# A change to a kernel

A Trainium2 kernel in raw Bass. Each change is traced through the code before it is run; then its result is given, and at the end why.

## The inputs

From the reference program:

~~~python
D_MODEL = 2048
BATCH = 1
SEQ = 256
DEPTH = 1
DEC_BATCH = 8
DEC_SEQ = 8
PAST_LEN = 2048
PAGE_SIZE = 128
SSM_WIDTH = 1024
SSM_GROUP_SIZE = 16
SSM_GROUPS = SSM_WIDTH // SSM_GROUP_SIZE
SSM_STATE = 64
DT_MIN = 0.001
DT_MAX = 0.1
HEAD_DIM = 128
HEADS_PER_GROUP = 4
WINDOWS = (128, 512, 2048)
DILATIONS = (1, 4, 16)
N_DIL_GROUPS = len(WINDOWS)
N_ATTN_HEADS = N_DIL_GROUPS * HEADS_PER_GROUP
QKV_WIDTH = N_ATTN_HEADS * HEAD_DIM
ATTN_OUT_WIDTH = HEADS_PER_GROUP * HEAD_DIM
ATTN_Q_BLOCK = 128
IN_SPLITS = (SSM_WIDTH, SSM_WIDTH + QKV_WIDTH, SSM_WIDTH + 2 * QKV_WIDTH,
             SSM_WIDTH + 3 * QKV_WIDTH, SSM_WIDTH + 3 * QKV_WIDTH + D_MODEL)
IN_WIDTH = SSM_WIDTH + 3 * QKV_WIDTH + 2 * D_MODEL
PEER_HEADS = 8
PEER_N_KEYS = 128
PEER_EXPERTS = PEER_N_KEYS ** 2
PEER_TOPK = 16
PEER_HALF_DIM = 128
PEER_QUERY_DIM = 2 * PEER_HALF_DIM
PEER_TOKEN_BLOCK = 128
DEEPNORM_ALPHA = (2.0 * DEPTH) ** 0.25
DEEPNORM_BETA = (8.0 * DEPTH) ** -0.25
LN_EPS = 1e-5
~~~

The reference program's inputs, by name, type and shape:

~~~text
x_prompt: float32 [1, 256, 2048]
x_sample: float32 [8, 8, 2048]
cache_kv_w128: float32 [8, 128, 2, 4, 128]
cache_kv_w512: float32 [8, 512, 2, 4, 128]
cache_kv_w2048: float32 [8, 2048, 2, 4, 128]
state_ssm: float32 [8, 64, 64, 2]
w_in: float32 [2048, 9728]
ssm_log_dt: float32 [64]
ssm_a_re: float32 [64, 64]
ssm_a_im: float32 [64, 64]
ssm_b_re: float32 [64, 64, 16]
ssm_b_im: float32 [64, 64, 16]
ssm_c_re: float32 [64, 16, 64]
ssm_c_im: float32 [64, 16, 64]
ssm_d: float32 [1024]
ssm_w_glu: float32 [1024, 1024]
w_branch_ssm: float32 [1024, 2048]
w_branch_attn: float32 [512, 2048]
w_out: float32 [2048, 2048]
ln1_g: float32 [2048]
ln1_b: float32 [2048]
peer_w_q: float32 [2048, 2048]
peer_sub_keys_1: float32 [128, 128]
peer_sub_keys_2: float32 [128, 128]
peer_u: float32 [16384, 2048]
peer_v: float32 [16384, 2048]
ln2_g: float32 [2048]
ln2_b: float32 [2048]
~~~

## The kernel

This version passes the check below. Parts that the changes do not touch are left out, as marked.

~~~python
from contextlib import ExitStack, contextmanager
import numpy as np
import concourse.bass as bass
from concourse import mybir
F32 = mybir.dt.float32
I32 = mybir.dt.int32
U32 = mybir.dt.uint32
ALU = mybir.AluOpType
ACT = mybir.ActivationFunctionType
AX = mybir.AxisListType
P = 128
D = 2048
KT = D // P
SEQ = 256
NB, NS = 8, 8
SAMPLE = NB * NS
T = SEQ + SAMPLE
PT = SEQ // P
HALF = D // 2
WS = 1024
QUADS = WS // P
STILES = 64 * 64 // P
PER_QUAD = STILES // QUADS
NFIN = 1 + NB
HD = 128
NG, NJ = 3, 4
WINDOWS, DILS = (128, 512, 2048), (1, 4, 16)
NHEAD = NG * NJ
QKV_TILES = 3 * NHEAD
CLASSES = (1, 4, NS)
CBLK = sum(CLASSES)
PAIRS = NJ // 2
LANES = 4
SPLIT = 5
CPARTS = ((0, 4), (4, 7), (7, 10), (10, CBLK))
CRING = len(CPARTS)
CSTEPS = NB // 2
CACHE_W = LANES * 4 * P
SUBS = 2 * len(CPARTS) * CSTEPS
FAR = 1.0e30
PH, PK, PTOP = 8, 128, 16
EXPERTS = PH * PTOP
HEADS = PT * PH
H_DVE = 3
H_ACT = KT - H_DVE
PAIRED = PH // 2
EA = PAIRED * PTOP
LAG = 2
AHEAD = 24
ROWS = HEADS * PTOP
DIAGS = 4
URING, VRING = 4, 8
VA = 4
ALPHA = 2.0 ** 0.25
EPS = 1e-5
NEG = -3.0e38
ROUND = 1.5 * 2.0 ** 23
TWO_PI_HI = 6.28125
TWO_PI_LO = 2.0 * float(np.pi) - TWO_PI_HI
PI_SAFE = 3.1415925
RING = 4
WSLOT = KT * P
PER_HEAD = 3 * NG
N_PRE = 8
N_SSM = N_PRE + 3 * QUADS
SSM_ORDER = [("u", 0)]
for _q in range(QUADS):
    SSM_ORDER += [("head", 2 * _q)] + ([("u", _q + 1)] if _q + 1 < QUADS else []) + [("head", 2 * _q + 1)]
SSM_AT = {t: n for n, t in enumerate(SSM_ORDER)}
assert N_PRE + len(SSM_ORDER) == N_SSM
FILL = 4
O_FILL = N_PRE + 2 * QUADS
N_X = QUADS + QKV_TILES
N_GLU = N_X + QUADS // 2
A_GS, A_GA, A_BS = 0, KT, 2 * KT
A_BA = A_BS + QUADS
A_OUT = A_BA + NJ
A_Q = A_OUT + KT
A_ALL = A_Q + KT
N_B = N_GLU + A_ALL
N_MERGE = N_B + 3 * KT
N_OUT = N_MERGE + KT
N_ALL = N_OUT + KT
assert N_GLU % RING == 0 and A_ALL % RING == 0
_R, _U = list(range(RING)), list(range(RING, 2 * RING))
HOME = (_U[:2] + _R) * 5 + _U[:2]
HOME += _U[2:] + _R + _U[:2] + _R
HOME += (_U + _R) * ((A_ALL - A_OUT) // (2 * RING))
assert len(HOME) == A_ALL and HOME[-RING:] == _R
BEFORE = [max((b for b in range(c) if HOME[b] == HOME[c]), default=None) for c in range(A_ALL)]
TURN = [HOME[:c].count(HOME[c]) + (N_GLU // RING if HOME[c] < RING else 0) + 1 for c in range(A_ALL)]
RING_USES = N_GLU // RING + HOME.count(0)
assert all(HOME.count(k) == HOME.count(0) for k in _R)
LAST_IN = [max(c for c in range(A_ALL) if HOME[c] == k) for k in range(2 * RING)]
SLOTS_B = 2 * KT
A_PRE = 6
QPARTS = KT // 2
A_DOTS = [4] * 4 + [3] * 12 + [2] * 3 + [0] * 13
# ... lines 99 to 105 stand in the diff
assert U_TO[-1] == EA and V_WIDE < V_TO[-1] + N_ADDS <= EA
assert min(i for i in range(SLOTS_B) if V_TO[i] > V_WIDE) > min(i for i in range(SLOTS_B) if U_TO[i] == EA)
LATE = 6
TOP_1, TOP_2 = 4, 16
HEAD_DOTTED = [next(i for i in range(SLOTS_B) if U_TO[i] >= (h + 1) * PTOP) for h in range(PAIRED)]
assert all(V_TO[i] <= PTOP * sum(d < i for d in HEAD_DOTTED) for i in range(SLOTS_B))
FILLS = N_X - N_SSM
HEAD_EVAC = [max(N_SSM, N_SSM - O_FILL + PER_HEAD * (j + 1)) for j in range(NJ)]
assert HEAD_EVAC[PAIRS - 1] == N_SSM and HEAD_EVAC[-1] == N_X
SLOTS = 12
assert FILLS == SLOTS
GATES_AT = {0: (0,), 1: (1,), 3: (2,), 5: (3,), 6: (4,), 7: (5,), 8: (6, 7)}
class Chain:
    def __init__(self, eng, sem):
        self.eng, self.sem, self.done, self.base, self.i, self.per = eng, sem, 0, 0, None, 0
    def link(self, ins):
        self.done += 1
        ins.then_inc(self.sem, 1)
        if self.i is None:
            self.eng.wait_ge(self.sem, self.done)
        else:
            self.eng.wait_ge(self.sem, self.i * self.per + self.done)
    @contextmanager
    def loop(self, steps, per):
        base = self.done
        with self.eng.Fori(0, steps) as i:
            self.i, self.per = i, per
            yield i
        assert self.done - base == per, (self.done - base, per)
        self.i, self.done = None, base + steps * per
class Region:
    def __init__(self, arena, lo, hi):
        self.arena, self.at, self.hi = arena, lo, hi
    def take(self, *shape):
        n = int(np.prod(shape))
        lo = self.at
        self.at += n + n % 2
        assert self.at <= self.hi, (self.at, self.hi, shape)
        v = self.arena[:, lo:lo + n]
        if len(shape) > 1:
            c = "abcd"[:len(shape)]
            v = v.rearrange(f"p ({' '.join(c)}) -> p {' '.join(c)}", **dict(zip(c[1:], shape[1:])))
        return v
def spread(ap, dim, n):
    shape = list(ap.shape)
    return ap.unsqueeze(dim).to_broadcast(shape[:dim] + [n] + shape[dim:])
def layer_kernel(nc, A, O):
    with ExitStack() as ctx:
        COLS = 53200
        arena = ctx.enter_context(nc.sbuf_tensor("arena", [P, COLS], F32))
        ps = ctx.enter_context(nc.psum_tensor("ps", [P, 8, 512], F32))
        def sem(name):
            return ctx.enter_context(nc.semaphore(name))
        r = Region(arena, 0, COLS)
        xT = r.take(KT, T)
        ring = r.take(RING, WSLOT)
        ident = r.take(P)
        lo_qkv = r.at
        qkv = r.take(QKV_TILES, T)
        lo_g = r.at
        gT = r.take(QUADS, T)
        lo_a = r.at
        r = Region(arena, lo_a, COLS)
        rot = r.take(2, STILES, SEQ)
        hi_rot = r.at
        mag = r.take(STILES)
        fre_z, fim_z = (r.take(STILES + PER_QUAD) for _ in range(2))
        fre, fim = fre_z[:, 0:STILES], fim_z[:, 0:STILES]
        h0m = r.take(STILES, 2, NB)
        rotx = r.take(2, 2, T)
        magx = r.take(2, T)
        mask = r.take(T)
        lo_m = r.at
        m1 = r.take(2, T)
        m2 = r.take(2, T)
        gw = r.take(2, T)
        hs = r.take(2, 2, T)
        hi_m = r.at
        uq = r.take(2, T)
        ypre = r.take(T)
        braw = r.take(2, P)
        craw = r.take(2, P)
        bbq = r.take(2, P)
        btq = r.take(2, P)
        ccq = r.take(2, P)
        dskip = r.take(QUADS)
        lo_fin = COLS - STILES * 2 * NFIN
        assert r.at <= lo_fin
        fin = Region(arena, lo_fin, COLS).take(STILES, 2, NFIN)
        r = Region(arena, lo_qkv + 8 * T, lo_g)
        half = r.take(2, STILES, SEQ // 2)
        r = Region(arena, lo_m, hi_m)
        s_h0 = r.take(STILES, 2, NB)
        s_dt, s_are, s_aim, s_x, s_n, s_r, s_u, s_sin, s_cos, s_br, s_bi, s_den, s_p, s_q = (
            r.take(STILES) for _ in range(14))
        r = Region(arena, lo_a, hi_rot)
        cache = r.take(CRING, CACHE_W)
        lo_qz = r.at
        qz0 = [r.take(NB * 40) for _ in range(2)]
        qz1 = [r.take(NB * 136) for _ in range(2)]
        qz2 = [r.take(SAMPLE * 33) for _ in range(2)]
        hi_qz = r.at
        pt0 = r.take(NG, P)
        pt1 = r.take(NG * PT, P)
        r = Region(arena, hi_rot, COLS)
        so = r.take(QUADS, T)
        dist = r.take(NG, SEQ)
        dist_c = r.take(NG, P)
        dist_n = r.take(NG, SAMPLE)
        slopes = r.take(NJ, NG)
        slopes_s = r.take(PAIRS, NG)
        vtok = r.take(PT, NG, P)
        vnew = r.take(NG, P)
        s0 = r.take(NG, P)
        sc = r.take(NG, P)
        sn = r.take(NG, SAMPLE)
        scn = arena[:, r.at - NG * (P + SAMPLE):r.at]
        st = r.take(3, 4)
        sig = r.take(2, T)
        s1 = r.take(NG, SEQ)
        ptc = r.take(NG, P)
        ptn = r.take(NG, SAMPLE)
        osamp = r.take(P)
        assert r.at <= lo_fin
        def at(lo, *shape):
            return Region(arena, lo, COLS).take(*shape)
        segs = [lo_qkv + (PER_HEAD * j + 1) * T for j in range(NJ)]
        ub = [at(lo, D) for lo in segs]
        diag = at(segs[0] + D, DIAGS, P)
        qh = at(segs[1] + D, 2, SEQ)
        r = Region(arena, segs[2] + D, segs[2] + 8 * T)
        k12 = r.take(2, PK)
        adiag = r.take(P)
        joined = r.take(P)
        r = Region(arena, segs[3] + D, segs[3] + 8 * T)
        pairs = r.take(SAMPLE)
        onesm = r.take(P)
        iota = r.take(PTOP)
        ln1 = r.take(2, KT)
        lo_v = lo_a
        lo_acc = lo_v + (VA - 1) * D
        lo_h = lo_acc + D
        lo_m = lo_h + D
        lo_gg = lo_m + 2 * D
        assert lo_gg + D == hi_rot
        vb = [at(lo_g, D)] + [at(lo_v + k * D, D) for k in range(VA - 1)] + [
            at(lo_m, D), at(lo_m + D, D), at(0, D), at(D, D)]
        acc_a, htok_a = at(lo_acc, D), at(lo_h, D)
        def v_in_u(e):
            return e >= V_WIDE and (e - V_WIDE) // URING % 2 == 0
        def v_home(e):
            return (ub if v_in_u(e) else vb)[e % VA]
        U_EXTRA = sum(v_in_u(e) for e in range(EA)) // URING
        r = Region(arena, lo_v, lo_acc)
        y_a, h_a = r.take(HALF), r.take(HALF)
        hT_a = r.take(KT, SAMPLE)
        q_a = r.take(HALF)
        qT_a = r.take(2 * PAIRED, P)
        x_a = r.take(HALF)
        r = Region(arena, lo_acc, lo_m)
        sig_a = r.take(2, HALF)
        prod_a = r.take(2, HALF)
        r = Region(arena, lo_m, lo_gg)
        m_a = r.take(HALF)
        mT_a = r.take(KT, SAMPLE)
        g1_a, b1_a = r.take(HALF), r.take(HALF)
        mT = at(lo_m, KT, SEQ)
        sq = mT
        yt, yt_a = at(2 * D, D), at(3 * D, HALF)
        g2, b2 = at(lo_acc, D), at(lo_h, D)
        r = Region(arena, (VRING - VA) * D, lo_qkv)
        ln2_rows, one_row = r.take(2 * D)[0:1], r.take(P)[0:1]
        r = Region(arena, lo_gg, hi_rot)
        gsg = r.take(2, 2, SEQ)
        gp = r.take(2, 2, SEQ)
        htok = [at(hi_rot, D), at(lo_gg, D)]
        lo_sx = hi_rot + QUADS * T
        sx = at(lo_sx, PT, 2 * PH, PK)
        sx_a = at(lo_sx, 2 * PAIRED, PK)
        rest = at(lo_sx, HALF)
        r = Region(arena, lo_sx + HALF, lo_sx + D)
        var, rv, rs, nt = (r.take(SEQ) for _ in range(4))
        r = Region(arena, lo_sx + PT * 2 * PH * PK, COLS)
        v16 = r.take(2, PTOP)
        i16 = r.take(2, PTOP)
        if16 = r.take(2, PTOP)
        t16 = r.take(PTOP)
        p16 = r.take(PTOP)
        ab = r.take(2, PTOP)
        abf = r.take(2, PTOP)
        e12 = r.take(2, PTOP)
        gsum = r.take(PAIRED)
        gsum_b, ginv = r.take(HEADS), r.take(1)
        oh = r.take(2, PTOP, PTOP)
        cand = r.take(PTOP, PTOP)
        sc2 = r.take(2, PK)
        eidx = r.take(PT, EXPERTS)
        gate = r.take(PT, EXPERTS)
        idxs = r.take(2, 2, 8)
        act_ = r.take(2 * PTOP)
        gel = r.take(HEADS, PTOP)
        wgt = r.take(PTOP)
        eidx_a, gate_a, act_a, gel_a, wgt_a = (r.take(EA) for _ in range(5))
        bns = r.take(4, 6)
        bna = r.take(2)
        bnx = r.take(2)
        lnr = r.take(4)
        wsem = [sem(f"weights_{k}") for k in range(RING)]
        csem = wsem + [sem(f"chunks_{k}") for k in range(RING)]
        chunk_at = [ring[:, k, :] for k in range(RING)] + ub
        first_stored = sem("first_heads_stored")
        used = sem("tile_multiplied")
        evac = sem("tile_evacuated")
        x_in = [sem(f"x_in_{c}") for c in range(4)]
        small_in = sem("ssm_small_in")
        dvc, poc = sem("dve_chain"), sem("pool_chain")
        su_dt, su_trig, su_rot, su_act = sem("dt"), sem("trig"), sem("tables"), sem("setup_act")
        su_arg = sem("trig_args")
        idx_ready = sem("expert_indices")
        b_in, c_in = sem("b_in"), sem("c_in")
        bb_ready, bt_done, bt_ready = sem("b_scaled"), sem("b_transposed"), sem("b_staged")
        cc_ready = sem("c_staged")
        bu_ready, bu_free = sem("bu_ready"), sem("bu_free")
        rotx_ready, magx_ready = sem("rotx_ready"), sem("magx_ready")
        h_ready, y_done, fin_done = sem("h_ready"), sem("y_done"), sem("final_copied")
        ypre_ready, g_ready = sem("ypre_ready"), sem("gelu_ready")
        stored = sem("outputs_stored")
        sig_ready, so_ready, glu_done = sem("glu_sigmoid"), sem("s5_out"), sem("glu_multiplied")
        att_in = sem("attention_constants")
        cache_in = [sem(f"cache_in_{k}") for k in range(CRING)]
        cache_used = sem("cache_used")
        qz_zero, qs_ready, qz_ready = sem("qz_zero"), sem("qs"), sem("qz")
        vt_done, vt_ready = sem("v_transposed"), sem("v_token_major")
        sc0_done, sc1_done = sem("scores_0"), sem("scores_1")
        mx, ex = sem("softmax_max"), sem("softmax_exp")
        p_ready = sem("probabilities")
        pt_done, pt_ready = sem("p_transposed"), sem("p_staged")
        o_done, o_ready = sem("attended"), sem("attention_out")
        os_ready = sem("sample_attention_staged")
        sg_ready, merged = sem("gates_sigmoid"), sem("merged")
        ln_in = sem("ln1_in")
        resid, mean_done, cent, sq_ready, var_done = (
            sem("residual"), sem("mean"), sem("centred"), sem("squared"), sem("variance"))
        rv_ready, rs_ready, nrm, h_done = sem("rv"), sem("rsqrt"), sem("normed"), sem("h_feature")
        h_rest = sem("h_last_features")
        qh_ready, psc_done, sx_ready = sem("query_staged"), sem("subkey_scores"), sem("scores_out")
        a_in, a_sig, a_m = sem("sample_in"), sem("sample_gates"), sem("sample_merged")
        a_t, a_tr, a_h, packed = (
            sem("sample_transposed"), sem("sample_staged"), sem("sample_h"), sem("sample_h_packed"))
        a_q, a_sxd, a_sx = sem("sample_queries"), sem("sample_subkeys"), sem("sample_scores")
        stat_in, stat_done = sem("half_statistics"), sem("statistics_joined")
        a_sq, a_rt = sem("sample_variance"), sem("sample_rsqrt")
        a_idx, a_gelu, a_summed = sem("sample_indices"), sem("sample_gelu"), sem("sample_summed")
        ua_used, va_used, a_f, ya_ready = (
            sem("sample_u_used"), sem("sample_v_used"), sem("sample_f"), sem("sample_y"))
        ht_done, ht_ready = sem("h_transposed"), sem("h_token_major")
        peer_in = sem("peer_small_in")
        gd_ready, ge_ready = sem("gate_diff"), sem("gate_exp")
        usem = [sem(f"u_rows_{k}") for k in range(URING)]
        vsem = [sem(f"v_rows_{k}") for k in range(VRING)]
# ... lines 366 to 377 left out
        def _(sp):
# ... lines 379 to 393 left out
            for n in range(RING, N_PRE):
                sp.wait_ge(used, n - RING + 1)
# ... lines 396 to 401 left out
            for m, (kind, x) in enumerate(SSM_ORDER):
                sp.wait_ge(used, N_PRE + m - RING + 1)
# ... lines 404 to 413 left out
            for n in range(N_SSM, N_SSM + RING - 1):
                sp.wait_ge(used, n - RING + 1)
# ... lines 416 to 424 left out
            for n in range(N_SSM + RING - 1, N_GLU):
                sp.wait_ge(used, n - RING + 1)
# ... lines 427 to 432 left out
            def chunks(lo, hi):
                for c in range(lo, hi):
                    k = HOME[c]
                    if BEFORE[c] is not None:
                        sp.wait_ge(used, N_GLU + BEFORE[c] + 1)
                    elif k < RING:
                        sp.wait_ge(used, N_GLU - RING + k + 1)
# ... lines 440 to 446 left out
            def stream(lo, hi):
                assert (hi - lo) % RING == 0 and lo % RING == 0
                with sp.Fori(0, (hi - lo) // RING) as i:
                    for k in range(RING):
                        sp.wait_ge(used, i * RING + (lo - RING + k + 1))
# ... lines 452 to 464 left out
            for hh in range(2):
                for c in range(2):
                    sp.dma_start(htok_a[hh * SAMPLE:(hh + 1) * SAMPLE, c * HALF:(c + 1) * HALF],
                                 h_a[c * SAMPLE:(c + 1) * SAMPLE, :]).then_inc(packed, 16)
            chunks(A_Q + 2 * RING, A_ALL)
            for n in range(N_B, N_MERGE):
                sp.wait_ge(used, n - RING + 1)
# ... lines 472 to 476 left out
            stream(N_OUT + RING, N_ALL)
            sp.wait_ge(used, N_ALL)
            sp.dma_start(ln2_rows, A["ln2"]).then_inc(l2_in, 16)
            sp.wait_ge(ya_ready, 1)
            for c in range(2):
                sp.dma_start(O["y"][SEQ:T, c * HALF:(c + 1) * HALF],
                             yt_a[c * SAMPLE:(c + 1) * SAMPLE, :]).then_inc(y_out, 16)
            for a in range(PT):
                for c in range(2):
                    sp.wait_ge(y_ready, 2 * a + c + 1)
                    sp.dma_start(O["y"][a * P:(a + 1) * P, c * HALF:(c + 1) * HALF],
                                 yt[:, c * HALF:(c + 1) * HALF]).then_inc(y_out, 16)
            sp.wait_ge(y_out, (2 + 2 * PT) * 16)
        @block.tensor
        def _(pe):
            for s, n in ((y_done, 2), (psc_done, 2), (v_used2, VRING), (bt_done, 1), (bu_ready, 1)):
# ... lines 493 to 497 left out
            for n in range(N_PRE):
# ... lines 499 to 506 left out
                ins.then_inc(used, 1)
            def tile(kind, x, parts=(0, 1)):
# ... lines 509 to 516 left out
                if 1 in parts:
                    ins.then_inc(used, 1)
# ... lines 519 to 563 left out
            def heads_tile(f, parts=(0, 1)):
# ... lines 565 to 570 left out
                if 1 in parts:
                    ins.then_inc(used, 1)
            def gate_tile(m):
# ... lines 574 to 582 left out
                matmuls(ps[:, 7, 0:T], lambda t: s[:, t, :], lambda t: gT[:, t, :],
                        QUADS).then_inc(used if m % 2 else glu_done, 1)
# ... lines 585 to 590 left out
            def values_transposed(p, hh):
# ... lines 592 to 597 left out
                for a in range(PT):
# ... lines 599 to 623 left out
            def window(lane, b, g, c):
                hh, half = lane // 2, lane % 2
                z, wide, at = ((qz0, 160, 32 * b), (qz1, 544, 128 * b + 32 * c), (qz2, 1056, 32 * (NS * b + c)))[g]
                return z[hh][:, half * wide + at:half * wide + at + 32]
            def cached(p, n, lo):
# ... lines 629 to 632 left out
                for blk in range(c0, c1):
                    g = 0 if blk == 0 else 1 if blk < SPLIT else 2
                    c = blk - (0, 1, SPLIT)[g]
                    at = lo + (g * P if lo == 0 else 0)
                    for lane in range(LANES):
                        ins = pe.matmul(ps[32 * lane:32 * lane + 32, 6, at:at + P], window(lane, b, g, c),
# ... lines 639 to 647 left out
            def probabilities_transposed(p, hh):
# ... lines 649 to 654 left out
                for g in range(NG):
                    for a in range(PT):
                        t = g * PT + a
# ... lines 658 to 660 left out
            def attended(p, hh):
# ... lines 662 to 666 left out
                for t in range(NG * PT):
                    ins = pe.matmul(ps[:, 0, P:SEQ], vtok[:, t % PT, t // PT, :], pt1[:, t, :],
                                    start=False, stop=(t == NG * PT - 1), skip_group_check=True)
# ... lines 670 to 688 left out
            def halves(bank, lhs, chunk, first):
                for b in range(2):
                    for c in range(2):
                        ins = pe.matmul(ps[c * SAMPLE:(c + 1) * SAMPLE, bank + b, :], lhs,
                                        chunk[:, c * HALF + b * 512:c * HALF + (b + 1) * 512],
                                        start=first, stop=True, skip_group_check=True)
                return ins
            def sample_product(n, steps, bank, lhs, first=0):
                for t in range(first, steps):
                    k = HOME[n + t]
                    pe.wait_ge(csem[k], 16 * TURN[n + t])
                    halves(bank, lhs(t), chunk_at[k], t == 0).then_inc(used, 1)
# ... lines 701 to 764 left out
            def query_chunk(t):
                b, k = t // QPARTS, HOME[A_Q + t]
                pe.wait_ge(csem[k], 16 * TURN[A_Q + t])
                for kk in range(2):
                    row = 2 * (t % QPARTS) + kk
                    for c in range(2):
                        at = (2 * kk + c) * 512
                        ins = pe.matmul(ps[c * SAMPLE:(c + 1) * SAMPLE, 6 + b, :], hT_a[:, row, :],
                                        chunk_at[k][:, at:at + 512], start=(row == 0), stop=True, skip_group_check=True)
                ins.then_inc(used, 1)
# ... lines 775 to 795 left out
            def merge_tile(i, k):
                p = 4 * (k % 2)
                def at(t):
                    n = 3 * k + t
                    pe.wait_ge(wsem[n % RING], i * (3 * 16) + 16 * (RING_USES + n // RING + 1))
                    return slot(n % RING)
                s = at(0)
                pe.wait_ge(merged, i * 4 + (k + 1))
                matmuls(ps[:, p, 0:SEQ], lambda t: s[:, t, :], lambda t: xT[:, t, 0:SEQ], KT).then_inc(used, 1)
                s = at(1)
                matmuls(ps[:, p + 1, 0:SEQ], lambda t: s[:, t, :], lambda t: xT[:, t, 0:SEQ], KT).then_inc(used, 1)
                s = at(2)
                matmuls(ps[:, p + 2, 0:SEQ], lambda t: s[:, t, :], lambda t: so[:, t, 0:SEQ], QUADS)
                matmuls(ps[:, p + 3, 0:SEQ], lambda t: s[:, QUADS + t, :], lambda t: qkv[:, PER_HEAD * t, 0:SEQ],
                        NJ).then_inc(used, 1)
# ... lines 811 to 819 left out
            for t in range(KT):
# ... lines 821 to 823 left out
                matmuls(ps[:, k, 0:SEQ], lambda u: slot(k)[:, u, :], lambda u: mT[:, u, :], KT).then_inc(used, 1)
# ... lines 825 to 834 left out
            def h_turned(q):
                for a in range(PT):
                    n = PT * q + a
# ... lines 838 to 842 left out
                    ins.then_inc(ht_done, 1)
# ... lines 844 to 848 left out
            def subkey_scores(i, k):
# ... lines 850 to 852 left out
                for a in range(PT):
                    ins = pe.matmul(ps[:, 2 + p, a * PK:(a + 1) * PK], qh[:, p, a * P:(a + 1) * P],
                                    k12[:, p, :], start=(a == 0), stop=(a == PT - 1), skip_group_check=True)
                ins.then_inc(psc_done, 1)
            def query_tile(k):
                pe.wait_ge(wsem[k % RING], 16 * (RING_USES + (N_OUT - N_B + k) // RING + 1))
                pe.wait_ge(qh_ready, k + 1)
                matmuls(ps[:, k % 2, 0:SEQ], lambda t: slot(k % RING)[:, t, :], lambda t: xT[:, t, 0:SEQ],
                        KT).then_inc(used, 1)
# ... lines 862 to 870 left out
            pe.wait_ge(ht_ready, 4 * PT)
# ... lines 872 to 874 left out
            for a in range(PT):
# ... lines 876 to 884 left out
                if a == 0:
                    pe.wait_ge(l2_in, 16)
                    pe.wait_ge(one_set, 1)
                    for q in range(8):
                        if q >= 2:
                            pe.wait_ge(l2_ready, q - 1)
                        pe.matmul(ps[:, 6 + q % 2, :], one_row, ln2_rows[:, q * 512:(q + 1) * 512],
                                  start=True, stop=True).then_inc(l2_spread, 1)
                def head(h, first, blocks):
                    for e in range(PTOP):
                        n = first + e
                        v = e % VRING
                        pe.wait_ge(vsem[v], h * (16 * PTOP // VRING) + (16 * (n // VRING + 1) + (16 * (EA // VA - U_EXTRA) if v < VA else 0)))
# ... lines 898 to 910 left out
                else:
# ... lines 912 to 915 left out
                    pe.wait_ge(quarter_used, VRING + LAG * PTOP)
# ... lines 917 to 921 left out
        def _(act):
# ... lines 923 to 933 left out
            for n in range(N_PRE):
                act.wait_ge(used, n + 1)
# ... lines 936 to 946 left out
            def stage_u(q):
                act.wait_ge(used, N_PRE + SSM_AT["u", q] + 1)
                act.wait_ge(ypre_ready, q)
                evacuate(uq[:, q % 2], SSM_AT["u", q] % 2)
            def stage_head(x):
                m = SSM_AT["head", x]
                act.wait_ge(used, N_PRE + m + 1)
# ... lines 954 to 977 left out
            def heads_tile(f):
                act.wait_ge(used, N_SSM + f + 1)
                evacuate(qkv[:, O_FILL + f, :], 7)
            def gate_tile(m):
                if m % 2 == 0:
                    act.wait_ge(glu_done, m // 2 + 1)
                else:
                    act.wait_ge(used, N_X + m // 2 + 1)
# ... lines 986 to 998 left out
            def stage_values(p, hh):
# ... lines 1000 to 1002 left out
                act.activation(vtok.rearrange("p a g d -> p a (g d)"), ps[:, 0:PT, 0:NG * P], ACT.Copy)
# ... lines 1004 to 1055 left out
            for g in range(2):
                act.wait_ge(used, N_GLU + (A_GA, A_BS)[g])
# ... lines 1058 to 1072 left out
            for b in range(2):
                act.wait_ge(used, N_GLU + A_Q + (b + 1) * QPARTS)
# ... lines 1075 to 1085 left out
            for i in range(KT):
                act.wait_ge(used, N_B + 3 * i + 2)
# ... lines 1088 to 1108 left out
            def stage_h(q):
                for a in range(PT):
                    n = PT * q + a
                    act.wait_ge(ht_done, n + 1)
# ... lines 1113 to 1115 left out
            for k in range(KT):
                p = k % 2
                act.wait_ge(used, N_OUT + k + 1)
# ... lines 1119 to 1121 left out
                act.activation(sx[:, :, k, :],
                               ps[:, 2 + p, 0:PT * PK].rearrange("p (a k) -> p a k", a=PT), ACT.Copy).then_inc(sx_ready, 1)
# ... lines 1124 to 1127 left out
            def head_gelu(h):
# ... lines 1129 to 1131 left out
                act.wait_ge(u_used, (h + 1) * PTOP + URING)
# ... lines 1133 to 1151 left out
        def _(pool):
# ... lines 1153 to 1185 left out
                    m, k = p * SUBS + n, n % CRING
                    if m >= CRING:
                        pool.wait_ge(cache_used, m - CRING + 1)
                    src = A[f"cache_{k}"][m // CRING]
                    pool.dma_start(cache[:, k, 0:src.shape[1]], src).then_inc(cache_in[k], 16)
            pool.wait_ge(fin_done, STILES + 2)
            caches(0, 0, 2)
            pool.wait_ge(att_in, 5 * 16)
            caches(0, 2, CRING)
            pool.wait_ge(qz_zero, 1)
            for p in range(PAIRS):
                for hh in range(2):
                    j = 2 * p + hh
                    pool.wait_ge(qs_ready, j + 1)
                    if p:
                        pool.wait_ge(cache_used, p * SUBS)
                    ins = spread_sample(hh, *(qkv[:, j * PER_HEAD + g, SEQ:T] for g in range(NG)))
                ins.then_inc(qz_ready, 1)
                caches(p, CRING, SUBS // 2 + CRING)
                pool.wait_ge(pt_ready, 5 * p + 5)
                for hh in range(2):
                    ins = spread_sample(hh, *(ptc[:, g, hh * SAMPLE:(hh + 1) * SAMPLE] for g in range(NG)))
                ins.then_inc(qz_ready, 1)
                caches(p, SUBS // 2 + CRING, SUBS)
                if p + 1 < PAIRS:
                    caches(p + 1, 0, CRING)
            def v_landed(e):
                return (usem if v_in_u(e) else vsem)[e % VA]
            def sample_rows(table, e, buf, sem_):
                off = bass.IndirectOffsetOnAxis(eidx_a[:, e:e + 1].bitcast(I32), 0)
                pool.indirect_dma_start(buf, None, A[table], off).then_inc(sem_, 16)
            def sample_u(e):
                pool.wait_ge(a_idx, e // PTOP + 1)
                if e >= URING:
                    pool.wait_ge(ua_used, e - URING + 1)
                sample_rows("peer_u", e, ub[e % URING], usem[e % URING])
            def sample_v(e):
                if e == 0:
                    pool.wait_ge(a_sx, 2)
                if e < V_WIDE:
                    if e >= VA:
                        pool.wait_ge(va_used, e - VA + 1)
                elif e < V_WIDE + URING:
                    pool.wait_ge(ua_used, EA)
                else:
                    pool.wait_ge(va_used, e - VA - URING + 1)
                sample_rows("peer_v", e, v_home(e), v_landed(e))
            pool.wait_ge(first_stored, PAIRS * 16)
            pool.wait_ge(stored, (NJ - PAIRS + 1) * 16)
            for k in range(URING):
                pool.wait_ge(used, N_GLU + LAST_IN[RING + k] + 1)
            for e in range(A_PRE + URING):
                sample_u(e)
            for e in range(VA):
                sample_v(e)
            for i in range(SLOTS_B):
                for e in range(max(A_PRE + URING, U_FROM[i]), U_TO[i]):
                    sample_u(e)
                for e in range(max(VA, V_FROM[i]), V_TO[i]):
                    sample_v(e)
            columns = eidx.rearrange("p a e -> p (a e)")
            def prompt_rows(table, n, buf, sem_):
                off = bass.IndirectOffsetOnAxis(columns[:, n:n + 1].bitcast(I32), 0)
                pool.indirect_dma_start(buf, None, A[table], off).then_inc(sem_, 16)
            def u_row(n):
                if n % PTOP == 0:
                    pool.wait_ge(idx_ready, n // PTOP + 1)
                pool.wait_ge(u_used, n + 1)
                prompt_rows("peer_u", n, ub[n % URING], usem[n % URING])
            def v_row(n):
                pool.wait_ge(v_used2, n + 1)
                last = n - (HEADS - LAG) * PTOP
                if last >= VRING:
                    pool.wait_ge(quarter_used, last + 1)
                prompt_rows("peer_v", n, vb[n % VRING], vsem[n % VRING])
            for e in range(V_TO[-1], EA):
                sample_v(e)
            for n in range(URING):
                pool.wait_ge(va_used, EA - 2 * URING + n + 1)
                u_row(n)
# ... lines 1266 to 1282 stand in the diff
                if n >= VRING:
                    v_row(n)
        @block.vector
        def _(dve):
            for s, n in ((bu_free, 2), (h_ready, 2), (merged, 2), (resid, RING), (u_used, URING),
                         (ypre_ready, 1), (dg_ready, 1)):
                dve.sem_inc(s, n)
            chain = Chain(dve, dvc)
            link = chain.link
            TT, TS, STT = dve.tensor_tensor, dve.tensor_scalar, dve.scalar_tensor_tensor
            dve.wait_ge(su_dt, 1)
            TT(s_u, s_are, s_dt, ALU.mult).then_inc(su_arg, 1)
            link(TT(s_x, s_aim, s_dt, ALU.mult))
            link(TS(s_n, s_x, 1.0 / (2.0 * float(np.pi)), ROUND, ALU.mult, ALU.add))
            link(TS(s_n, s_n, -ROUND, None, ALU.add))
            link(STT(s_r, s_n, -TWO_PI_HI, s_x, ALU.mult, ALU.add))
            link(STT(s_r, s_n, -TWO_PI_LO, s_r, ALU.mult, ALU.add))
            link(TS(s_r, s_r, PI_SAFE, -PI_SAFE, ALU.min, ALU.max))
            link(STT(s_p, s_r, -1.0, s_r, ALU.mult, ALU.max))
            TS(s_p, s_p, -1.0, float(np.pi) / 2, ALU.mult, ALU.add).then_inc(su_arg, 1)
            dve.memset(fre_z[:, STILES:], 0.0)
            dve.memset(fim_z[:, STILES:], 0.0)
            link(TT(s_den, s_are, s_are, ALU.mult))
            link(TT(s_q, s_aim, s_aim, ALU.mult))
            link(TT(s_den, s_den, s_q, ALU.add))
            link(dve.reciprocal(s_den, s_den))
            dve.wait_ge(su_act, 1)
            link(TT(h0m.rearrange("p s c b -> p s (c b)"), s_h0.rearrange("p s c b -> p s (c b)"),
                    spread(mag, 2, 2 * NB), ALU.mult))
            dve.wait_ge(su_trig, 1)
            TT(s_br, mag, s_cos, ALU.mult)
            link(TT(s_bi, mag, s_sin, ALU.mult))
            link(TS(s_br, s_br, -1.0, None, ALU.add))
            TT(fre, s_br, s_are, ALU.mult)
            TT(fim, s_bi, s_are, ALU.mult)
            TT(s_q, s_bi, s_aim, ALU.mult)
            link(TT(s_n, s_br, s_aim, ALU.mult))
            TT(fre, fre, s_q, ALU.add)
            link(TT(fim, fim, s_n, ALU.subtract))
            TT(fre, fre, s_den, ALU.mult)
            link(TT(fim, fim, s_den, ALU.mult))
            dve.tensor_copy(rot[:, 0, :, 0], s_cos)
            link(dve.tensor_copy(rot[:, 1, :, 0], s_sin))
            n = 1
            while n < SEQ:
                c, s = rot[:, 0, :, 0:n], rot[:, 1, :, 0:n]
                cn = rot[:, 0, :, n - 1:n].to_broadcast([P, STILES, n])
                sn_ = rot[:, 1, :, n - 1:n].to_broadcast([P, STILES, n])
                a_, b_ = half[:, 0, :, 0:n], half[:, 1, :, 0:n]
                TT(a_, c, cn, ALU.mult)
                link(TT(b_, s, sn_, ALU.mult))
                link(TT(rot[:, 0, :, n:2 * n], a_, b_, ALU.subtract))
                TT(a_, c, sn_, ALU.mult)
                link(TT(b_, s, cn, ALU.mult))
                link(TT(rot[:, 1, :, n:2 * n], a_, b_, ALU.add))
                n *= 2
            dve.sem_inc(su_rot, 1)
            def states(i, j):
                p = j % 2
                s = i * PER_QUAD + j
                bu = ps[:, 2 + 2 * p:4 + 2 * p, 0:T]
                cos, sin = spread(rotx[:, p, 0, :], 1, 2), spread(rotx[:, p, 1, :], 1, 2)
                dve.wait_ge(bu_ready, i * PER_QUAD + (j + 2))
                dve.wait_ge(rotx_ready, i * PER_QUAD + (j + 1))
                dve.wait_ge(h_ready, i * PER_QUAD + (j + 2))
                TT(m1, bu, cos, ALU.mult)
                TT(m2, bu, sin, ALU.mult).then_inc(bu_free, 1)
                dve.wait_ge(bu_free, i * PER_QUAD + (j + 3))
                TT(gw[:, 0, :], m1[:, 0, :], m2[:, 1, :], ALU.add)
                link(TT(gw[:, 1, :], m1[:, 1, :], m2[:, 0, :], ALU.subtract))
                starts = gw[:, :, SEQ:T:NS]
                link(TT(starts, starts, h0m[:, s], ALU.add))
                dve.wait_ge(magx_ready, i * PER_QUAD + (j + 1))
                for c in range(2):
                    ins = dve.tensor_tensor_scan(m1[:, c, :], magx[:, p, :], gw[:, c, :], 0.0, ALU.mult, ALU.add)
                link(ins)
                TT(m2, m1, cos, ALU.mult)
                link(TT(gw, m1, sin, ALU.mult))
                dve.wait_ge(y_done, i * PER_QUAD + (j + 1))
                dve.wait_ge(fin_done, i * PER_QUAD + (j + 1))
# ... lines 1363 to 1393 left out
            dve.memset(arena[:, lo_qz:hi_qz], 0.0).then_inc(qz_zero, 1)
# ... lines 1395 to 1481 left out
            dve.wait_ge(used, N_GLU + A_OUT)
# ... lines 1483 to 1486 left out
            dve.wait_ge(used, N_GLU + A_Q)
# ... lines 1488 to 1543 left out
            def sample_dot(e):
                k = e % URING
                if e == 0:
                    dve.wait_ge(packed, 4 * 16)
                dve.wait_ge(usem[k], 16 * (e // URING + 1))
                dve.tensor_tensor_reduce(ub[k], ub[k], htok_a, 1.0, 0.0, ALU.mult, ALU.add,
                                         act_a[:, e:e + 1]).then_inc(ua_used, 1)
            def sample_add(e):
# ... lines 1552 to 1555 left out
                k = e % VA
                if v_in_u(e):
                    dve.wait_ge(usem[k], 16 * (EA // URING + (e - V_WIDE) // (2 * URING) + 1))
                elif e >= V_WIDE:
                    dve.wait_ge(vsem[k], 16 * (V_WIDE // VA + (e - V_WIDE) // (2 * VA) + 1))
                else:
                    dve.wait_ge(vsem[k], 16 * (e // VA + 1))
# ... lines 1563 to 1583 left out
            for i in range(KT):
                p = i % 2
                dve.wait_ge(sg_ready, i + 1)
                dve.wait_ge(used, N_B + 3 * i + 3)
# ... lines 1588 to 1590 left out
            for i in range(KT):
                dve.wait_ge(used, N_MERGE + i + 1)
# ... lines 1593 to 1616 left out
            def dot(n):
                k = n % URING
                if n % PTOP == 0 and n >= 2 * PTOP:
                    dve.wait_ge(gelu_ready, n // PTOP - 1)
                dve.wait_ge(usem[k], 16 * ((EA + n) // URING + U_EXTRA + 1))
# ... lines 1622 to 1630 left out
            def diagonal(n):
                dve.wait_ge(v_used2, n + 1 + VRING - DIAGS)
                e = n % PTOP
                TS(diag[:, n % DIAGS, :], ident, wgt[:, e:e + 1], None, ALU.mult).then_inc(dg_ready, 1)
            def add_quarter(n):
                v, e = n % VRING, n % PTOP
                dve.wait_ge(vsem[v], 16 * (n // VRING + 1) + (16 * (EA // VA - U_EXTRA) if v < VA else 0))
                dve.wait_ge(quarter_used, n - (HEADS - LAG) * PTOP + VRING)
                lo = 512 if n < ROWS - PTOP else 0
                STT(rest[:, lo:], vb[v][:, HALF + lo:], wgt[:, e:e + 1], rest[:, lo:], ALU.mult,
# ... lines 1641 to 1649 left out
            dve.wait_ge(ht_ready, 4 * PT)
# ... lines 1651 to 1654 left out
            for n in range(TOP_1, TOP_2):
# ... lines 1656 to 1658 left out
            for n in range(TOP_2, AHEAD):
                dot(n)
            dve.wait_ge(sx_ready, KT + 2)
            dve.memset(one_row, 1.0).then_inc(one_set, 1)
            def second_norm(a):
                f = ps[:, 4 * a:4 * a + 4, :]
                dve.wait_ge(v_used2, VRING + EXPERTS * (a + 1))
# ... lines 1666 to 1674 left out
                y4, g4 = (v.rearrange("p (q n) -> p q n", q=4) for v in (yt, g2))
# ... lines 1676 to 1678 left out
                for c in range(2):
                    one = slice(c * HALF, (c + 1) * HALF)
                    STT(yt[:, one], yt[:, one], lnr[:, 1:2], b2[:, one], ALU.mult, ALU.add).then_inc(y_ready, 1)
            sample_f = ps[:, 4:6, :]
            for h in range(HEADS):
# ... lines 1684 to 1686 left out
                if h == HEADS - LAG:
                    dve.wait_ge(idx_ready, HEADS)
                    dve.memset(rest, 0.0).then_inc(quarter_used, VRING)
                if h > HEADS - LAG:
                    dve.wait_ge(quarter_used, (h - (HEADS - LAG)) * PTOP + VRING)
                weights(h)
                for e in range(PTOP):
# ... lines 1694 to 1701 left out
                    if h == PH - 1 and e == 4:
                        dve.wait_ge(l2_ready, 8)
                        half_norm(2, sample_f, [(slice(c * SAMPLE, (c + 1) * SAMPLE), *(
                            v[:, c * HALF:(c + 1) * HALF] for v in (g2, b2))) for c in range(2)],
                            6, yt_a).then_inc(ya_ready, 1)
# ... lines 1707 to 1713 left out
def constants():
# ... lines 1715 to 1734 left out
    return {
        "ident": np.eye(P, dtype=f), "ones": np.full((P, P), 1.0 / D, f), "mask": mask.astype(f),
# ... lines 1737 to 1742 left out
def lay_out(x):
    tok = np.concatenate([x["x_prompt"].reshape(SEQ, D), x["x_sample"].reshape(SAMPLE, D)])
# ... lines 1745 to 1760 left out
    rows = (x["w_in"][:, lo:lo + D], x["w_in"][:, lo + D:], x["w_branch_ssm"], x["w_branch_attn"], x["w_out"], w_q)
# ... lines 1762 to 1788 left out
    def half_rows(a):
        return a.reshape(-1, 2, HALF).transpose(1, 0, 2).reshape(-1, HALF)
    out["x_halves"] = half_rows(x["x_sample"].reshape(SAMPLE, D))
# ... lines 1792 to 1797 left out
OUTS = {"y": (T, D), "kv": (P, 2 * NHEAD, T), "ssm": (P, STILES, 2, NFIN)}
def kernel(**inputs):
# ... lines 1800 to 1812 left out
    return (y[:SEQ][None], y[SEQ:].reshape(NB, NS, D), *prompt, ssm[:1], *sample, ssm[1:])
~~~

## The check

Each version is built for the chip and then run in the instruction-level simulator with its race detector on. The run must end, and the outputs must be finite and agree with the reference within bounds. A version can fail by a data race, a semaphore race, a deadlock, NaN or inf, wrong values, a read of memory that it has not written, or a refusal by the build. The simulator fills memory that was never written with NaN and refuses most reads of bytes that still belong to an earlier tile.

## Change 1, to the kernel above

~~~diff
--- before.py
+++ after.py
@@ -99,7 +99,7 @@
 A_ADDS = [0, 0, 0, 1] + [2] * 12 + [1] * 3 + [2, 2, 1] * 3 + [2, 1] + [1, 0]
 N_ADDS = 2
 V_WIDE = EA - 6 * URING
-V_EARLY = VA + 2
+V_RING = VA + 2
 U_TO = [A_PRE + sum(A_DOTS[:i + 1]) for i in range(SLOTS_B)]
 V_TO = [sum(A_ADDS[:i + 1]) for i in range(SLOTS_B)]
 U_FROM, V_FROM = [A_PRE] + U_TO[:-1], [0] + V_TO[:-1]
@@ -1266,17 +1266,19 @@
             for n in range(VA):
                 pool.wait_ge(va_used, EA - VA + n + 1)
                 v_row(n)
-            for n in range(URING, TOP_2 + URING):
+            for n in range(URING, TOP_2):
                 u_row(n)
             pool.wait_ge(var_done, 1)
-            for n in range(VA, V_EARLY):
+            for n in range(VA, V_RING):
+                v_row(n)
+            for n in range(TOP_2, TOP_2 + URING):
+                u_row(n)
+            for n in range(V_RING, VRING):
+                pool.wait_ge(used, N_ALL - RING + n - V_RING + 1)
                 v_row(n)
             for n in range(TOP_2 + URING, AHEAD):
                 u_row(n)
-            pool.wait_ge(used, N_ALL)
             pool.wait_ge(ht_done, 4 * PT)
-            for n in range(V_EARLY, VRING):
-                v_row(n)
             for n in range(ROWS):
                 if n + AHEAD < ROWS:
                     u_row(n + AHEAD)
~~~

### Trace

1. Hunks.
   - `V_EARLY` becomes `V_RING`; the value stays VA + 2 = 6.
   - In the Pool stream, the first u loop shrinks from n = 4..19 to n = 4..15.
   - v rows 4 and 5 (`vb[4]`, `vb[5]`) come after `var_done` as before. u rows 16..19 now follow them.
   - v rows 6 and 7 move ahead of u rows 20..23. Each is preceded by a wait on `used` at N_ALL - RING + n - 6 + 1.
   - The wait `used >= N_ALL` is removed. `ht_done >= 4 * PT` stays, but now stands after v rows 6 and 7.

2. Name check. `V_RING` replaces `V_EARLY` in both of its loops. `VRING` = 8 is a separate name. No undefined name appears in the printed lines.

3. Are the row sequences complete? u: 0..3, 4..15, 16..19, 20..23, then n + 24. v: 0..3, 4..5, 6..7, then n >= 8. Each row is fetched once and in rising order per table. The semaphores `usem[n % 4]` and `vsem[n % 8]` therefore keep their counts.

4. v rows 4 and 5. `vb[4]` and `vb[5]` sit at `lo_m` and `lo_m + D`, which is 4096 columns, exactly `mT` (16 x 256) and its alias `sq`. The wait `var_done >= 1` still precedes them. u rows 4..15 also precede them, and u row 0 already needed `idx_ready >= 1`. Removing rows 16..19 from in front of them takes away only later dot counts. The last variance read is covered by `var_done`.

5. Can the new order hang? u row 19 waits for `u_used >= 20`; with the preset of 4, that is 16 dots, on rows 0..15, all issued earlier. u row 23 needs dot 19, whose row is issued before v row 6. The new waits name counts that PE reaches with weights loaded by SP (`stream(N_OUT + RING, N_ALL)`), not by Pool. The printed lines give no cycle.

6. v rows 6 and 7: which bytes? `vb` ends with `at(0, D), at(D, D)`, so row 6 writes columns 0..2047 and row 7 writes 2048..4095. `xT` is the first `take`, 16 x 320 = 5120 columns from 0; `ring` starts at 5120. Row 6 thus covers xT tiles 0..5 and part of 6, and row 7 the rest of 6 up to part of 12. Neither touches a ring slot.

7. Who still reads xT? `query_tile(k)` multiplies `lambda t: xT[:, t, 0:SEQ]` over all KT tiles for every k = 0..15 and then increments `used`, reaching N_OUT + k + 1. With N_ALL = N_OUT + 16, row 6 waits for N_ALL - 3, so k = 12 is done while k = 13, 14, 15 may still read xT. Row 7 waits for N_ALL - 2, leaving k = 14, 15. A per-slot count suits a weight slot, whose last reader is one tile, but every query tile reads xT.

8. Does anything else order the writes after tile 15? `v_row` waits `v_used2 >= n + 1`, and PE presets it to 8, so 7 and 8 are met at once. `last` is far below VRING. u rows 16..19 need `idx_ready >= 2` and 16 dots. Those need heads 0 and 1 (query tiles 0..3) and the token-major h (`ht_ready >= 4 * PT`).

9. Could the dots imply tile 15 through the transposes? That would need the last `h_turned` to be issued after the last `query_tile` on PE. The loop that places them is left out. What is printed leans the other way: DVE waits `ht_ready`, runs dots up to 23, and only afterwards waits `sx_ready` at KT + 2 for the last scores. That order fits dots running beside query tiles. The old code also held `used >= N_ALL` beside `ht_done`.

10. Transposes. `ht_done >= 4 * PT` now follows the writes. Yet u row 16 needs 13 dots, and the printed DVE order puts dots from 4 on behind `ht_ready >= 4 * PT`, so those reads look covered.

11. Does a queue order help? The writes are indirect DMAs issued from Pool and the reads are TensorE's moving operand. The Trainium skill describes engines as independent, ordered only by semaphores, and the semaphore waited for is two or three tiles short.

12. Weighing. Forecast: an unordered overlap between the v row 6 and 7 gathers and the xT reads of query tiles 13..15, which the race detector should report before any wrong value is compared. The remaining doubt is the unseen placement of `h_turned`, which could order the dots after tile 15.

Verdict before the run: it fails with a data race (chance of passing: 11 in 100).

### Result

The version failed with a data race.

~~~text
RaceCondition: Single-core race (core 0)
WRITE(arena) without proper synchronization with prior op READ(arena) which is PE instruction #3550, but this WRITE is only synchronized with PE instructions through #3511. The current op is SDMA packets on SWDGE queue 0 (qPoolDynamic) engines 0,1,2,3,4,5,6,7,8,9,10,11,12,13,14,15 (#218 on engine 0).
Prior Instruction I-4192 :  PE Matmult wait:S[query_staged]>=16 out=[dt.float32@ps_set+512:[[4096, 128], [1, 256]]] in=[dt.float32@arena_set:[[53200, 128], [1, 256]], dt.float32@arena_set+11264:[[53200, 128], [1, 128]]] start_tensor_calc=True stop_tensor_calc=False tile_size=(128, 128) tile_position=(0, 0) 
Current Instruction I-6532 :  PL DMACopy out=[dt.float32@arena_set:[[53200, 128], [1, 2048]]] in=[dt.float32@in_peer_v_set:[[2048, 16384], [1, 2048]], dt.int32@arena_set+51836:[[53200, 128], [1, 1]], R[Pool_last_index_6530]] queue=qPoolDynamic mode=Copy oob_is_err=True cce_op=AluOpType.bypass single_packet=False ant_dge_precooked=False  update:S[v_rows_6]+=16
~~~

## Trying a fix

Step 7 found it. The read waits for `query_staged` >= 16, writes bank 1 and takes weights from 11264, ring slot 3: `query_tile(15)`. The write, `v_rows_6`, fills columns 0..2047 of `xT`. Both rows must wait for `used` at `N_ALL`, the last reader's count.

~~~diff
--- before.py
+++ after.py
@@ -1275,5 +1275,5 @@
                 u_row(n)
             for n in range(V_RING, VRING):
-                pool.wait_ge(used, N_ALL - RING + n - V_RING + 1)
+                pool.wait_ge(used, N_ALL)
                 v_row(n)
             for n in range(TOP_2 + URING, AHEAD):
~~~

Count `N_ALL` puts both gathers after tile 15's last `xT` read, while rows 6 and 7 stay ahead of u rows 20..23. The transposes should be covered through the dots that u row 19 needs. The new risk is a cycle, if a query tile needed dots 20..23; the printed waits of `query_tile` name only weights and `qh_ready`. A hidden overlap through left-out lines remains a smaller doubt. Chance of passing: 88 in 100.

The patched version passed the check.

The patch cures the reported race and passed; it was not run on a chip. It gives up the per-tile release and puts u rows 20..23 behind `N_ALL`. "Must" is too strong, since buffers outside `xT` would also do, and "the last reader's count" is that of the query tiles: `ht_done` counts the transposes. The cover for the transposes through the dots rests on left-out lines.

## Why change 1 failed

By the skill pages, engines are ordered only by semaphores, so another engine may overwrite a buffer only once a wait shows, directly or through other engines, that its last reader is done. Before the change `pool.wait_ge(used, N_ALL)` protected both rows, with `ht_done` beside it. Row 7's count left two tiles open, so it likely has a like gap (not named). A chip can therefore overwrite `xT` under the matmul (not run).

The trace in hindsight. Step 7 decided it.

One false statement, in step 4: removing rows 16..19 "takes away only later dot counts". `u_row(16)` also waits `idx_ready` >= 2, so that wait went from in front of rows 4 and 5 too.

Steps 8 to 10 leaned on left-out lines: which query tiles feed heads 0 and 1, where `h_turned` is called, and the body of the dot loop from `TOP_1`. The first result settles the doubt in steps 9 and 12: no dot or transpose orders row 6 after tile 15. The patched version leaves `ht_done` after both rows and passes, which agrees with step 10's cover for the transposes, though the printed lines do not show it.

To carry over. When one wait for the last tile is split into per-slot counts, check that each buffer released has had its last reader by that count; a moving operand shared by every tile is free only after the final tile.
